# A change to a kernel

A Trainium2 kernel in Tile. Each change is traced through the code before it is run; then its result is given, and at the end why.

## The inputs

From the reference program:

~~~python
D_MODEL = 2048
BATCH = 1
SEQ = 512
DEPTH = 1
ATTN_WIDTH = D_MODEL // 2
ATTN_HEAD_DIM = 128
ATTN_HEADS = ATTN_WIDTH // ATTN_HEAD_DIM
DILATED_BRANCHES = ((128, 1), (512, 4), (2048, 16))
ROPE_THETA = 500000.0
ROPE_DIM = ATTN_HEAD_DIM // 4
HG_WIDTH = D_MODEL - ATTN_WIDTH
HG_EXPAND = 128
HG_HEADS = HG_WIDTH // HG_EXPAND
HG_CHUNK = 64
MIX_WIDTH = ATTN_WIDTH + HG_WIDTH
IN_COLS = 3 * ATTN_WIDTH + 4 * HG_WIDTH
D_FF = 4 * D_MODEL
N_MOD = 6
EPS = 1e-6
kernel_name = 'hybrid_dilated_attn_hgrn2_block'
_drawn_inputs = setup_inputs
def setup_inputs(seed: int = 0) -> dict:
    key = jax.random.key(seed)
    ks = jax.random.split(key, 20)
    f32 = jnp.float32
    nrm = lambda k, shape, scale: jax.random.normal(k, shape, f32) * scale
    gain = lambda k, shape: 1.0 + 0.05 * jax.random.normal(k, shape, f32)
    x = jax.random.normal(ks[0], (BATCH, SEQ, D_MODEL), f32)
    c = jax.random.normal(ks[1], (BATCH, D_MODEL), f32)
    positions = (jnp.arange(SEQ, dtype=jnp.int32)[None, :]
                 + jax.random.randint(ks[2], (BATCH, 1), 0, 4096, dtype=jnp.int32))
    return {
        'x': x,
        'c': c,
        'positions': positions,
        'norm1_w': gain(ks[3], (DEPTH, D_MODEL)),
        'w_ada': nrm(ks[4], (DEPTH, D_MODEL, N_MOD * D_MODEL), 0.5 * D_MODEL ** -0.5),
        'b_ada': nrm(ks[5], (DEPTH, N_MOD * D_MODEL), 0.02),
        'w_in': nrm(ks[6], (DEPTH, D_MODEL, IN_COLS), D_MODEL ** -0.5),
        'q_norm_w': gain(ks[7], (DEPTH, ATTN_HEAD_DIM)),
        'k_norm_w': gain(ks[8], (DEPTH, ATTN_HEAD_DIM)),
        'attn_out_norm_w': gain(ks[9], (DEPTH, ATTN_WIDTH)),
        'hg_lb_logits': nrm(ks[10], (DEPTH + 1, HG_WIDTH), 0.5),
        'hg_norm_w': gain(ks[11], (DEPTH, HG_EXPAND)),
        'w_out': nrm(ks[12], (DEPTH, MIX_WIDTH, D_MODEL), MIX_WIDTH ** -0.5),
        'norm2_w': gain(ks[13], (DEPTH, D_MODEL)),
        'w_ff1': nrm(ks[14], (DEPTH, D_MODEL, D_FF), D_MODEL ** -0.5),
        'w_ff2': nrm(ks[15], (DEPTH, D_FF, D_MODEL), D_FF ** -0.5),
    }
def setup_inputs(seed=0):
    import zlib
    import numpy as np
    out = dict(_drawn_inputs(seed))
    spreads = {}
    factors = {'norm1_w': 4.863,
     'q_norm_w': 8.0,
     'k_norm_w': 8.0,
     'attn_out_norm_w': 31.162,
     'hg_lb_logits': 7.483,
     'hg_norm_w': 7.366,
     'norm2_w': 8.0}
    for name, (base, spread) in spreads.items():
        noise = np.random.default_rng([zlib.crc32(name.encode()), seed]).standard_normal(out[name].shape)
        drawn = base * np.exp(spread * noise) if base else spread * noise
        out[name] = __import__('jax').numpy.asarray(drawn.astype(out[name].dtype))
    for name, factor in factors.items():
        out[name] = (out[name] * factor).astype(out[name].dtype)
    return out
~~~

## The kernel

This version passes the check below. Parts that the changes do not touch are left out, as marked.

~~~python
from contextlib import ExitStack
import concourse.bass as bass
import concourse.tile as tile
from concourse import mybir
from concourse._compat import with_exitstack
from concourse.masks import make_identity
F32 = mybir.dt.float32
F32R = mybir.dt.float32r
I32 = mybir.dt.int32
AF = mybir.ActivationFunctionType
ALU = mybir.AluOpType
AX = mybir.AxisListType
P = 128
D = 2048
S = 512
NK = D // P
NT = S // P
AH = 8
HH = 8
DH = 128
FF = 4 * D
EPS = 1e-6
MAGIC = 12582912.0
# ... lines 24 to 27 left out
NLEV = 6
QS = float(DH) ** -0.5
def _split(nc, pool, src, n=512, eng=None, scale=None):
    hi = pool.tile([P, 512], F32R, name="whi", tag="whi")[:, 0:n]
    lo = pool.tile([P, 512], F32R, name="wlo", tag="wlo")[:, 0:n]
    if scale is None:
        nc.scalar.copy(hi, src)
        _split.low = (eng or nc.vector).tensor_tensor(lo, src, hi.bitcast(F32), op=ALU.subtract)
    else:
        nc.scalar.activation(hi, src, AF.Copy, scale=scale)
        _split.low = nc.vector.scalar_tensor_tensor(lo, src, scale, hi.bitcast(F32), op0=ALU.mult, op1=ALU.subtract)
    return hi, lo
@with_exitstack
def hybrid_block(ctx, tc, x, c, positions, norm1_w, w_ada, b_ada, w_in, q_norm_w, k_norm_w,
# ... lines 42 to 48 left out
    win_v = w_in[0].rearrange("(k p) n -> p k n", p=P)
# ... lines 50 to 52 left out
    const = ctx.enter_context(tc.tile_pool(name="const", bufs=1))
    pw = ctx.enter_context(ExitStack())
    wr = pw.enter_context(tc.tile_pool(name="wr", bufs=4))
    pa = ctx.enter_context(ExitStack())
    ca = pa.enter_context(tc.tile_pool(name="ca", bufs=1))
    dr = ctx.enter_context(tc.tile_pool(name="dr", bufs=1, space=bass.MemoryType.DRAM))
    ps = ctx.enter_context(tc.tile_pool(name="ps", bufs=4, space=bass.MemoryType.PSUM))
    def bank(name, tag="bg"):
        return ps.tile([P, 512], F32, name=name, tag=tag)
    ident = const.tile([P, P], F32, name="ident")
    make_identity(nc, ident)
    mhalf = const.tile([P, 32], F32, name="mhalf")
    pool.memset(mhalf, -0.5)
    sc = const.tile([P, NK], F32, name="sc")
    dve.memset(sc, 0.0)
    act.activation(sc, sc, AF.Sigmoid)
    crow = ca.tile([P, P], F32, name="crow", tag="rows")
# ... lines 70 to 74 left out
    n1c = const.tile([P, NK], F32, name="n1c")
    dve.tensor_copy(n1c, ps_c[:, NK:2 * NK])
    bcol = const.tile([P, 96], F32, name="bcol")
# ... lines 78 to 80 left out
    rows = ca.tile([P, P], F32, name="rows", tag="rows")
    pool.memset(rows, 0.0)
    posi = ca.tile([NT, P], I32, name="posi")
# ... lines 84 to 88 left out
    cols = const.tile([P, 48], F32, name="cols")
    n2c, aoc, hgc, posc = cols[:, 0:16], cols[:, 16:24], cols[:, 40:41], cols[:, 44:48]
    rw = ca.tile([P, 2, 32], F32, name="rw")
    wcol = ca.tile([P, 2], F32, name="wcol")
# ... lines 93 to 96 left out
    lnc_sb = ca.tile([P, 512], F32, name="lnc_sb")
    pool.dma_start(lnc_sb, lnc)
    hgm = ca.tile([P, NLEV, 32], F32, name="hgm")
    pool.dma_start(hgm, hgmask.rearrange("p (l t) -> p l t", t=32))
    ifq = ca.tile([P, 16], F32, name="ifq")
    pool.dma_start(ifq, inv_freq.broadcast_to([P, 16]))
    asked, marks = [None], []
    def gemv(view, vec, col0, n=512, early=False):
        accs = [(work("acc") if early else gv.tile([P, 512], F32, name="acc"))[:, 0:n] for _ in range(2)]
        nk = 512 // n
        for k0 in range(0, NK, nk):
            raw = slot("araw") if early else gv.tile([P, 512], F32, name="araw", bufs=4)
# ... lines 109 to 120 left out
    def run_all(g):
        for _ in g:
            pass
        return gemv.acc
    def to_cols(accs, dst):
        nb = accs[0].shape[1] // P
        parts = 1 if nb == 4 else 2
        if parts == 1:
            dve.tensor_tensor(accs[0], accs[0], accs[1], op=ALU.add)
        yield
        pc = bank("pc")
        for j in range(nb):
            for u in range(parts):
                c = (j * parts + u) * P
                pe.transpose(pc[:, c:c + P], accs[u][:, j * P:(j + 1) * P], ident)
        for j in range(nb):
            c = pc[:, j * parts * P:(j + 1) * parts * P]
            act.activation(c, c, AF.Copy, accum_out=dst[:, j:j + 1])
    g1c = const.tile([P, NK], F32, name="g1c")
    s1c = const.tile([P, NK], F32, name="s1c")
    g2c = const.tile([P, NK], F32, name="g2c")
    s2c = const.tile([P, NK], F32, name="s2c")
    gcol = const.tile([P, NK], F32, name="gcol")
    def mod_cols(kind, b, dst, nw, n=512, early=False):
        for _ in gemv(ada_v, sc, kind * D + b * n, n, early):
            yield
        nb = n // P
        d = dst[:, b * nb:(b + 1) * nb]
        yield from to_cols(gemv.acc, d)
        dve.tensor_tensor(d, d, bcol[:, kind * NK + b * nb:kind * NK + (b + 1) * nb], op=ALU.add)
        if nw is not None:
            mod_cols.last = dve.scalar_tensor_tensor(d, d, 1.0, nw[:, b * nb:(b + 1) * nb], op0=ALU.add, op1=ALU.mult)
        yield
    def mod_rows(kind, dst, lag=3):
        col = gcol
        for b in range(4):
            yield from mod_cols(kind, b, col, None)
        for _ in range(lag):
            yield
        pr = bank("pr")
        pe.transpose(pr[0:NK, 0:P], col, ident)
        row = work("row")
        act.copy(row[0:NK, 0:P], pr[0:NK, 0:P])
        nc.sync.dma_start(dst.rearrange("o (r p) -> (o r) p", p=P), row[0:NK, 0:P])
        yield
    evacuated = []
    def load_w(view, k0, c0, n=512, eng=None, ahead=True, raws=None, behind=False, cast_behind=False, gain=None):
        with tc.high_priority() if ahead else ExitStack():
            raw = wr.tile([P, 2, n], F32, name="wraw", tag="raw", bufs=4)
            with tc.issue_after(marks[-3].ins) if behind else ExitStack():
                nc.sync.dma_start(raw, view[:, k0:k0 + 2, c0:c0 + n])
            if raws is not None:
                raws[:] = [raw[:, 0], raw[:, 1]]
            with tc.issue_after(evacuated[0].ins) if cast_behind and evacuated else ExitStack():
                return [_split(nc, wr, raw[:, j], n, eng if j else None, None if gain is None else gain[:, k0 + j:k0 + j + 1])
                        for j in range(2)]
    def tok_mm(banks, hi, lo, whi, wlo, first, last):
        for ti in range(NT):
            ts = slice(ti * P, (ti + 1) * P)
            pe.matmul(banks[ti], lhsT=hi[:, ts], rhs=whi, start=first, stop=False)
            pe.matmul(banks[ti], lhsT=hi[:, ts], rhs=wlo, start=False, stop=False)
            pe.matmul(banks[ti], lhsT=lo[:, ts], rhs=whi, start=False, stop=last)
    def ch_mm(banks, hi, lo, whi, wlo, first, last):
        for j in range(len(banks)):
            js = slice(j * P, (j + 1) * P)
            pe.matmul(banks[j], lhsT=whi[:, js], rhs=hi, start=first, stop=False)
            pe.matmul(banks[j], lhsT=whi[:, js], rhs=lo, start=False, stop=False)
            pe.matmul(banks[j], lhsT=wlo[:, js], rhs=hi, start=False, stop=last)
    def rstd_of(dst, ss, n, inv_n):
        dve.tensor_scalar(dst, ss, inv_n, EPS, op0=ALU.mult, op1=ALU.add)
        pool.tensor_tensor(dst, dst, mhalf[:, 0:n], op=ALU.pow)
    io = pa.enter_context(tc.tile_pool(name="io", bufs=30))
    pk = ctx.enter_context(ExitStack())
    gv = pk.enter_context(tc.tile_pool(name="gv", bufs=2))
    wk = pk.enter_context(tc.tile_pool(name="wk", bufs=8))
    atp = pk.enter_context(tc.tile_pool(name="atp", bufs=1))
    sm = pk.enter_context(tc.tile_pool(name="sm", bufs=4))
    edge = ctx.enter_context(tc.tile_pool(name="edge", bufs=1, side="right"))
    edge.tile([P, 24], F32, name="edge_pad")
    ph1 = ctx.enter_context(ExitStack())
    ph0 = ctx.enter_context(ExitStack())
    hp1 = ph1.enter_context(tc.tile_pool(name="hp1", bufs=1, side="right"))
    hp0 = ph0.enter_context(tc.tile_pool(name="hp0", bufs=1, side="right"))
    def slot(name, dt=F32):
        return io.tile([P, 512], dt, name=name, tag="io")
    def work(name, dt=F32):
        return wk.tile([P, 512], dt, name=name, tag="wk")
    def pair(i):
        return [(hp0, hp1)[i % 2].tile([P, S], F32R, name=f"{c}{i}", tag=f"{c}{i}") for c in ("hi", "lo")]
    def split_to(hl, src):
        act.copy(hl[0], src)
        dve.tensor_tensor(hl[1], src, hl[0].bitcast(F32), op=ALU.subtract)
# ... lines 213 to 215 left out
    def first_groups(c_f, c_q, before, after):
        bt = [bank("prj", tag="mm") for _ in range(4)]
        bc = [bank("prc") for _ in range(2)]
        for k0 in range(0, NK, 2):
            before(k0)
            wt = load_w(win_v, k0, c_f, ahead=False, gain=g1c)
            wc = load_w(win_v, k0, c_q, 256, None, ahead=False, gain=g1c)
            for j in range(2):
                k = k0 + j
                ch_mm(bt, hhi[k], hlo[k], *wt[j], k == 0, k == NK - 1)
                ch_mm(bc, hhi[k], hlo[k], *wc[j], k == 0, k == NK - 1)
            after(k0)
        return bt, bc
    shift_done, behind = set(), []
    def shift_gen(b):
        yield from mod_cols(0, b, s1c, None, 512, True)
        shift_done.add(b)
    def shift_block(k0):
        behind.extend((k0, k0 + 1))
        for _ in range(8):
            bg_step()
        while k0 == NK - 2 and len(shift_done) < 4:
            bg_step()
        for k in [k for k in behind if k // 4 in shift_done]:
            shifted(k)
            behind.remove(k)
    def shifted(k):
        for d in (hhi[k], xnT[k]):
            act.activation(d, xnT[k], AF.Identity, scale=g1c[:, k:k + 1], bias=s1c[:, k:k + 1])
        dve.tensor_tensor(hlo[k], xnT[k], hhi[k].bitcast(F32), op=ALU.subtract)
    bgw = []
    def bg_step():
        while bgw:
            try:
                return next(bgw[0])
            except StopIteration:
                bgw.pop(0)
    tasks = []
    def tick(n=1):
        for _ in range(n):
            while tasks:
                try:
                    next(tasks[0])
                    break
                except StopIteration:
                    tasks.pop(0)
    owed = [0.0]
    def project(c0, mm, rate=1.85, after=None):
        banks = [bank("prj", tag="mm") for _ in range(4)]
        for k0 in range(0, NK, 2):
# ... lines 266 to 280 left out
    def split_mix():
        if len(mixp) == NK or mix[korder[len(mixp)]] is None:
            return False
        mixp.append(pair(len(mixp)))
        split_to(mixp[-1], mix[korder[len(mixp) - 1]])
        return True
    def split_early(k):
        if k >= 8 and len(mixp) < k - 1:
            split_mix()
    def evac(banks, name):
        ts = []
        for ti in range(NT):
            t = slot(name)
            with tc.high_priority():
                evacuated[:] = [act.copy(t, banks[ti])]
            ts.append(t)
        return ts
    def qk_norm(ts, i, rs):
        for ti in range(NT):
            jk = wk.tile([P, 512], F32, name="jk", tag="ev", bufs=2)
# ... lines 301 to 305 left out
            r = sm.tile([P, 4, 4, 16], F32, name="rot", bufs=2)
# ... lines 307 to 322 left out
    def qk(c0, name, i):
        ts = evac(project(c0, tok_mm), name)
        rs = sm.tile([P, NT, 4], F32, name=f"rs{i}", bufs=2)
        bgw.insert(0, qk_norm(ts, i, rs))
        return ts if i else (ts, rs)
    def attention(qr, ks, vs):
        qs, rsq = qr
        place = {3: (0, 0), 2: (1, 0), 0: (1, 384), 1: (2, 0)}
        def heads_t(h):
            tT = []
            for i, src in enumerate((qs, ks)):
                pt = bank("ptq")
                for ti in range(NT):
                    pe.transpose(pt[:, ti * P:(ti + 1) * P], src[ti][:, h * DH:(h + 1) * DH], ident)
                t = work("qT")
                act.activation(t, pt, AF.Copy, scale=wcol[:, i:i + 1])
                tT.append(t)
            return tT
        def scores(h, qT, kT):
            lsum = sm.tile([P, NT], F32, name="lsum")
            m = sm.tile([P, NT], F32, name="m")
# ... lines 344 to 373 left out
        def values(h, p_sb, lsum):
            hs = slice(h * DH, (h + 1) * DH)
            po = bank("po")
            for ti in range(NT):
                b, o = place[ti]
                for sj in range(ti + 1):
                    pe.matmul(po[:, ti * P:(ti + 1) * P], lhsT=p_sb[b][:, o + sj * P:o + (sj + 1) * P],
                              rhs=vs[sj][:, hs], start=sj == 0, stop=sj == ti)
            dve.reciprocal(lsum, lsum)
            for ti in range(NT):
                dve.tensor_scalar(qs[ti][:, hs], po[:, ti * P:(ti + 1) * P], lsum[:, ti:ti + 1], None, op0=ALU.mult)
# ... lines 385 to 400 left out
    def attention_norm(aos):
        ssa = sm.tile([P, NT, 2], F32, name="ssa", bufs=1)
        ra = sm.tile([P, NT], F32, name="ra", bufs=1)
        for ti in range(NT):
            for u in range(2):
                jk = wk.tile([P, 512], F32, name="jk", tag="ev", bufs=2)
                act.activation(jk, aos[u][ti], AF.Square, accum_out=ssa[:, ti, u:u + 1])
        dve.tensor_reduce(ra, ssa, axis=AX.X, op=ALU.add)
# ... lines 409 to 413 left out
    def attention_out(aos):
        for u in range(2):
            for h in range(4):
                to_mix(u * 4 + h, aos[u], slice(h * DH, (h + 1) * DH), aoc[:, u * 4 + h:u * 4 + h + 1])
                yield
    def to_mix(k, src, hs, wcol):
        pt = bank("ptm")
        for ti in range(NT):
            pe.transpose(pt[:, ti * P:(ti + 1) * P], src[ti][:, hs], ident)
        mix[k] = slot("mix")
        act.activation(mix[k], pt, AF.Identity, scale=wcol)
    at_bufs = []
    def forget(hd, src, f, bias=0.0):
        act.activation(f, src, AF.Sigmoid, bias=bias)
        dve.tensor_scalar(f, f, omlb[:, hd:hd + 1], lb[:, hd:hd + 1], op0=ALU.mult, op1=ALU.add)
    def hgrn_q(ht):
# ... lines 430 to 436 left out
        for q in qs:
            sg = wk.tile([P, 512], F32, name="sg", tag="ev", bufs=2)
# ... lines 439 to 442 left out
    def blocks32(dst, lhs, rhs):
        for b in range(16):
            r0 = (b % 4) * 32
            bs = slice(b * 32, b * 32 + 32)
            pe.matmul(dst[r0:r0 + 32, (b // 4) * 32:(b // 4) * 32 + 32], lhsT=lhs[:, bs], rhs=rhs[:, bs],
                      start=True, stop=True)
    def hgrn_head(h, f, q, vs, ss, lead):
        hs = slice(h * DH, (h + 1) * DH)
        AT = at_bufs[h % 2]
        far_sb = atp.tile([P, 6, P], F32, name="far_sb")
# ... lines 453 to 455 left out
        near = sm.tile([P, 4, 32], F32, name="near", bufs=2)
        def level(L):
            with tc.high_priority(offset=400):
                return level_ops(L)
# ... lines 460 to 476 left out
        def masked(src, l0, nl):
            mt = work("mt")[:, 0:nl * P].rearrange("p (l b t) -> p l b t", l=nl, t=32)
            for l in range(nl):
                dve.tensor_tensor(mt[:, l], src[:, l], hgm[:, l0 + l:l0 + l + 1].broadcast_to([P, 4, 32]), op=ALU.mult)
            if nl == 4:
                dve.tensor_tensor(mt[:, 0:2], mt[:, 0:2], mt[:, 2:4], op=ALU.add)
            return mt
# ... lines 484 to 536 left out
        for u in range(2):
            pe.matmul(pE[:, u * 256:(u + 1) * 256], lhsT=z256[:, u * P:(u + 1) * P], rhs=z256[:, 256:512], start=True, stop=True)
        act.copy(far_sb[:, 2:6].rearrange("p b t -> p (b t)"), pE)
        yield
        if h == 2:
            yield
        tile_of = {(i, i): AT[:, i] for i in range(4)}
        for i, at in enumerate(((0, 1), (2, 3), (0, 2), (0, 3), (1, 2), (1, 3))):
            tile_of[at] = far_sb[:, i]
        po = bank("pho")
        for ti in range(NT):
            for sj in range(ti + 1):
                pe.matmul(po[:, ti * P:(ti + 1) * P], lhsT=tile_of[(sj, ti)], rhs=vs[sj][:, hs],
                          start=sj == 0, stop=sj == ti)
        act.copy(f, po)
        for ti in range(NT):
            t = slice(ti * P, (ti + 1) * P)
            act.activation(q[:, t], f[:, t], AF.Square, accum_out=ss[:, h, ti:ti + 1])
        yield
    def hgrn(fs, qs, vs, rs, lead=0):
        ss = sm.tile([P, 4, NT], F32, name="hss", bufs=2)
        for h in range(4):
            yield from hgrn_head(h, fs[h], qs[h], vs, ss, 0 if h else lead)
        rstd_of(rs.rearrange("p t h -> p (t h)"), ss.rearrange("p t h -> p (t h)"), 16, 1.0 / DH)
    def hg_gate(ht):
        gb = project(6144 + ht * 512, tok_mm, after=split_early if ht else None)
        gs = []
        for ti in range(NT):
            g = slot("gg")
            with tc.high_priority():
                evacuated[:] = [act.copy(g, gb[ti])]
            gs.append(g)
        for g in gs:
            sg = wk.tile([P, 512], F32, name="sg", tag="ev", bufs=2)
            act.activation(sg, g, AF.Tanh, scale=0.5)
            dve.tensor_scalar(sg, sg, 0.5, 0.5, op0=ALU.mult, op1=ALU.add)
            dve.tensor_tensor(g, g, sg, op=ALU.mult)
        return gs
    def hg_out(ht, gs, os_, rs):
        def normed(h):
            hs = slice(h * DH, (h + 1) * DH)
            for ti in range(NT):
                dve.scalar_tensor_tensor(gs[ti][:, hs], os_[h][:, ti * P:(ti + 1) * P], rs[:, h, ti:ti + 1],
                                         gs[ti][:, hs], op0=ALU.mult, op1=ALU.mult)
        def turned(h):
            to_mix(8 + ht * 4 + h, gs, slice(h * DH, (h + 1) * DH), hgc)
# ... lines 583 to 602 left out
    gate1 = dr.tile([1, D], F32, name="gate1")
    gate2 = dr.tile([1, D], F32, name="gate2")
# ... lines 605 to 608 left out
    for i in range(2):
        at = ca.tile([P, 4, P], F32, name=f"AT{i}")
        pool.memset(at, 0.0)
        at_bufs.append(at)
    def keep(banks, name, scale=1.0):
        ts = []
        for b in banks:
            t = slot(name)
            act.activation(t, b, AF.Copy, scale=scale)
            ts.append(t)
        return ts
    def shift_through(col0):
        yield from gemv(win_v, s1c, col0, early=col0 < 4096 + 512)
        col = sm.tile([P, 8], F32, name="scol", bufs=2)
        yield from to_cols(gemv.acc, col[:, 0:4])
        for h in range(4):
            if col0 == 3072:
                dve.tensor_scalar(col[:, 4 + h:5 + h], col[:, h:h + 1], QS, None, op0=ALU.mult)
                sg = wk.tile([P, 512], F32, name="sg", tag="ev", bufs=2)
                act.activation(sg, hq0[h], AF.Sigmoid, scale=1.0 / QS, bias=col[:, h:h + 1])
                dve.scalar_tensor_tensor(hq0[h], hq0[h], col[:, 4 + h:5 + h], sg, op0=ALU.add, op1=ALU.mult)
            else:
                f, hd = ((f0, h), (f1, 4 + h))[(col0 - 4096) // 512]
                forget(hd, f[h], f[h], col[:, h:h + 1])
        yield
    def first_stage(c_f, c_q):
        order = mybir.EngineType
        with tc.manual_schedule(engines={order.PE, order.SP, order.Activation, order.DVE}):
            return first_steps(c_f, c_q)
    def first_steps(c_f, c_q):
        scz = slot("scz").rearrange("p (k m) -> p k m", m=32)
        rbc = work("rbc")
        pool.memset(scz, 0.0)
        xs = [[slot("xs") for _ in range(4)] for _ in range(NT)]
        ssx = sm.tile([P, NT, 4], F32, name="ssx", bufs=1)
        rx = sm.tile([P, NT], F32, name="rx", bufs=1)
        xT, raws, wraws, accs, parts = [], {}, {}, {}, {}
        on_pe = (0, 1, 3, 5)
        def fetch_block(b):
            raws[b] = []
            for p in range(8):
                raw = gv.tile([P, 512], F32, name="araw", bufs=4) if p % 4 == 3 else slot("araw")
                raw = raw.rearrange("p (k n) -> p k n", n=256)
                asked[0] = nc.sync.dma_start(raw, ada_v[:, 2 * p:2 * p + 2, D + b * 256:D + (b + 1) * 256])
                raws[b].append(raw)
        def fetch_pair(k0):
            wraws[k0] = []
            for c, n in ((c_f, 512), (c_q, 256)):
                raw = wr.tile([P, 2, n], F32, name="wraw", tag="raw", bufs=4)
                asked[0] = nc.sync.dma_start(raw, win_v[:, k0:k0 + 2, c:c + n])
                wraws[k0].append(raw)
        def split_w(k):
            parts[k] = [_split(nc, wr, raw[:, k % 2], raw.shape[2], None, g1c[:, k:k + 1]) for raw in wraws[k - k % 2]]
        def split_x(ks):
            for k in ks:
                hl = pair(k)
                hhi.append(hl[0])
                hlo.append(hl[1])
                split_to(hl, xT[k])
        def squares(q):
            for ti in range(NT):
                jk = work("jk")
                with tc.issue_after(sc_ready.ins), tc.issue_after(sig_ready.ins):
                    if ti == NT - 1:
                        dve.tensor_tensor_reduce(jk, xs[ti][q], xs[ti][q], op0=ALU.mult, op1=ALU.add, scale=1.0, scalar=0.0,
                                                 accum_out=ssx[:, ti, q:q + 1])
                    else:
                        act.activation(jk, xs[ti][q], AF.Square, accum_out=ssx[:, ti, q:q + 1])
        def turn_x(q):
            for j in range(4):
                pt = bank("ptx", tag="mm")
                for ti in range(NT):
                    pe.transpose(pt[:, ti * P:(ti + 1) * P], xs[ti][q][:, j * P:(j + 1) * P], ident)
                t = slot("xT")
                dve.tensor_copy(t, pt)
                xT.append(t)
        def summed(b, rounds):
            if b not in accs:
                accs[b] = bank("gp")
            for r in rounds:
                for j in range(4):
                    k = 4 * r + j
                    pe.matmul(accs[b][32 * j:32 * j + 32, 0:256], lhsT=scz[:, k], rhs=raws[b][k // 2][:, k % 2],
                              start=r == 0, stop=r == 3)
        def summed_out(b):
            t = work("acc")[:, 0:256]
            act.copy(t, accs[b][:, 0:256])
            pc = bank("pc")
            for j in range(2):
                pe.transpose(pc[:, j * P:(j + 1) * P], t[:, j * P:(j + 1) * P], ident)
            dve.tensor_reduce(g1c[:, 2 * b:2 * b + 2], pc[:, 0:256].rearrange("p (j a m) -> p j a m", j=2, m=32)[:, :, :, 0],
                              axis=AX.X, op=ALU.add)
            finish_scale(b)
        def finish_scale(b):
            d = g1c[:, 2 * b:2 * b + 2]
            dve.tensor_tensor(d, d, bcol[:, NK + 2 * b:NK + 2 * b + 2], op=ALU.add)
            mod_cols.last = dve.scalar_tensor_tensor(d, d, 1.0, n1c[:, 2 * b:2 * b + 2], op0=ALU.add, op1=ALU.mult)
        def gathered(b):
            accs[b] = [work("acc")[:, 0:256] for _ in range(2)]
            for k in range(NK):
                raw, acc = raws[b][k // 2][:, k % 2], accs[b][k % 2]
                if k < 2:
                    dve.tensor_scalar(acc, raw, sc[:, k:k + 1], None, op0=ALU.mult)
                else:
                    dve.scalar_tensor_tensor(acc, raw, sc[:, k:k + 1], acc, op0=ALU.mult, op1=ALU.add)
        def gathered_out(b):
            for _ in to_cols(accs[b], g1c[:, 2 * b:2 * b + 2]):
                pass
            finish_scale(b)
        def token_scale():
            pr = bank("prow")
            for ti in range(NT):
                pe.transpose(pr[:, ti * P:(ti + 1) * P], rx[:, ti:ti + 1].broadcast_to([P, P]), ident)
            act.copy(rbc, pr)
        def scale_x(ks):
            for k in ks:
                dve.tensor_tensor(xT[k], xT[k], rbc, op=ALU.mult)
        for q in range(4):
            for ti in range(NT):
                asked[0] = nc.sync.dma_start(xs[ti][q], x_t[:, ti, q * 512:(q + 1) * 512])
        for q in range(4):
            squares(q)
            turn_x(q)
            if q == 0:
                dve.tensor_copy(scz[:, :, 0], sc)
                fetch_block(0)
                fetch_pair(0)
            if q:
                split_x((2 * q - 2, 2 * q - 1))
        fetch_block(1)
        fetch_pair(2)
        summed(0, range(4))
        summed_out(0)
        split_w(0)
        dve.tensor_reduce(rx, ssx, axis=AX.X, op=ALU.add)
        rstd_of(rx, rx, NT, 1.0 / D)
        split_w(1)
        fetch_block(2)
        bt = [bank("prj", tag="mm") for _ in range(4)]
        bc = [bank("prc") for _ in range(2)]
        def dense(k, between=None):
            fine, coarse = parts.pop(k)
            first, last = k == 0, k == NK - 1
            for n, (hs, w) in enumerate(((hhi, 0), (hlo, 0), (hhi, 1))):
                for banks, ws in ((bt, fine), (bc, coarse)):
                    for j in range(len(banks)):
                        pe.matmul(banks[j], lhsT=ws[w][:, j * P:(j + 1) * P], rhs=hs[k], start=first and n == 0,
                                  stop=last and n == 2)
                if n == 1 and between:
                    between()
        def next_scale(b):
            if b in on_pe:
                summed_out(b)
            elif b < 8:
                gathered_out(b)
        for k0 in range(0, NK, 2):
            b = k0 // 2 + 1
            if k0 + 4 < NK:
                fetch_pair(k0 + 4)
            if b + 2 < 8:
                fetch_block(b + 2)
            if 2 * b + 4 < NK:
                split_x((2 * b + 4, 2 * b + 5))
            if b < 8 and b not in on_pe:
                gathered(b)
            dense(k0)
            if b in on_pe:
                summed(b, range(4))
            if k0 == 0:
                token_scale()
            elif k0 < NK - 2 and b in on_pe:
                scale_x(range(k0, k0 + 4))
            elif k0 == NK - 2:
                scale_x((0, 1, 2, 3))
            dense(k0 + 1, lambda: next_scale(b))
            for k in (k0 + 2, k0 + 3):
                if k < NK:
                    split_w(k)
        scale_x(range(12, NK))
        xnT[:] = xT
        for _ in range(16):
            bg_step()
        return bt, bc, rbc
    def staggered(a, b, n_a, n_b):
        for g, n in ((a, n_a), (b, n_b)):
            for _ in range(n):
                next(g)
                yield
        yield from a
        yield from b
    bgw.append(staggered(shift_through(4096), shift_through(3072), NK + 1, 6))
    xnT = []
    bt, bc, rbc = first_stage(4096, 3072)
    f0 = keep(bt, "f")
    hq0 = keep(bc, "gq", QS)
    for t in f0 + hq0:
        pool.tensor_tensor(t, t, rbc, op=ALU.mult)
    with tc.issue_after(mod_cols.last.ins):
        posf = ca.tile([NT, P], F32, name="posf")
        dve.tensor_copy(posf, posi)
        ps_v = bank("ps_v")
        pe.transpose(ps_v[:, 0:P], rows, ident)
        pe.transpose(ps_v[:, P:P + NT], posf, ident[0:NT, 0:NT])
        dve.tensor_copy(cols[:, 0:41], ps_v[:, 0:41])
        dve.tensor_copy(posc, ps_v[:, P:P + NT])
        lbm = ca.tile([P, 8], F32, name="lbm")
        lbe = ca.tile([P, 16], F32, name="lbe")
        lb = ca.tile([P, 8], F32, name="lb")
        omlb = ca.tile([P, 8], F32, name="omlb")
# ... lines 818 to 826 left out
        rot_w = ca.tile([P, 2, 4, NT, 16], F32, name="rot_w")
        cosT, sinT = (work(n)[:, 0:NT * 16].rearrange("p (t f) -> p t f", f=16) for n in ("cosT", "sinT"))
        rp = work("rp")
        ang, rem, half, co = (rp[:, i * 64:(i + 1) * 64] for i in range(4))
        for ti in range(NT):
# ... lines 832 to 855 left out
        for i in range(2):
            for j, (tab, h) in enumerate(((cosT, 0), (sinT, 1), (cosT, 1), (sinT, 0))):
                w = rw[:, i:i + 1, h * 16:(h + 1) * 16].broadcast_to([P, NT, 16])
                pool.tensor_tensor(rot_w[:, i, j], tab, w, op=ALU.mult)
    bt, bc = first_groups(4096 + 512, 3072 + 256, lambda k0: None, shift_block)
    f1 = keep(bt, "f")
    hq0 += keep(bc, "gq", QS)
    for t in f1 + hq0[2:]:
        pool.tensor_tensor(t, t, rbc, op=ALU.mult)
    later.insert(0, shift_through(4096 + 512))
    ordered = ctx.enter_context(ExitStack())
    ordered.enter_context(tc.manual_schedule(engines={mybir.EngineType.PE}))
    hrs = [sm.tile([P, 4, NT], F32, name=f"hrs{i}", bufs=1) for i in range(2)]
# ... lines 869 to 871 left out
    bgw[:] = later
    tasks.append(hgrn(f0, hq0, hv0, hrs[0], 3))
    q0 = qk(0, "aq", 0)
    k0_ = qk(1024, "ak", 1)
# ... lines 876 to 878 left out
    hv1 = evac(project(5120 + 512, tok_mm), "gi")
    tasks.append(hgrn(f1, hq1, hv1, hrs[1]))
    q1 = qk(512, "aq", 0)
    k1 = qk(1024 + 512, "ak", 1)
# ... lines 883 to 885 left out
    tasks.append(attention_norm((q0[0], q1[0])))
    tasks.append(hg_out(0, gs, f0, hrs[0]))
    tasks.append(attention_out((q0[0], q1[0])))
    gs = hg_gate(1)
    tasks.append(hg_out(1, gs, f1, hrs[1]))
    while bgw:
        bg_step()
    def project_out(q, rate, after):
        banks = [bank("prj", tag="bg" if q % 2 and i < 2 else "mm") for i in range(4)]
        for i0 in range(0, NK, 2):
            for j, (whi, wlo) in enumerate(load_w(wout_v, korder[i0], q * 512, cast_behind=q == 0 and i0 == 2)):
                i = i0 + j
                while q == 0 and len(mixp) <= i:
                    if not split_mix():
                        tick()
                while q == 0 and split_mix():
                    pass
                tok_mm(banks, *mixp[i], whi, wlo, i == 0, i == NK - 1)
                tick(2 if q == 0 and i < 10 else 1)
                owed[0] += rate
                while owed[0] >= 1.0:
# ... lines 907 to 910 left out
    def nothing(i):
        pass
# ... lines 913 to 917 left out
    up = pw.enter_context(tc.tile_pool(name="up", bufs=1))
    xr = pw.enter_context(tc.tile_pool(name="xr", bufs=4))
    up_ = ctx.enter_context(ExitStack())
    gp = up_.enter_context(tc.tile_pool(name="gp", bufs=1))
    x1p = up_.enter_context(tc.tile_pool(name="x1p", bufs=1))
    gv = up_.enter_context(tc.tile_pool(name="gv2", bufs=2))
    wk = gv
    gate1_bc = gp.tile([P, D], F32, name="gate1_bc", tag="gate")
    for q in range(4):
        qs_ = slice(q * 512, (q + 1) * 512)
        nc.sync.dma_start(gate1_bc[:, qs_], gate1[:, qs_].broadcast_to([P, 512]))
    bgw.append(mod_rows(5, gate2, 7))
    x1 = [[x1p.tile([P, 512], F32, name=f"x1_{ti}_{q}") for q in range(4)] for ti in range(NT)]
    x1d = dr.tile([S, D], F32, name="x1d").rearrange("(t p) d -> p t d", p=P)
    ss2 = const.tile([P, NT, 4], F32, name="ss2")
    r2 = const.tile([P, NT], F32, name="r2")
    uT = [up.tile([P, S], F32, name=f"u{k}") for k in range(NK)]
    h2 = [None] * NK
    def x1_transposed(q, tag):
        for _ in range(3 if q < 3 else 2):
            yield
        for j in range(4):
            k = q * 4 + j
            pt = bank("pt2", tag=tag)
            for ti in range(NT):
                pe.transpose(pt[:, ti * P:(ti + 1) * P], x1[ti][q][:, j * P:(j + 1) * P], ident)
            act.activation(uT[k], pt, AF.Copy, scale=g2c[:, k:k + 1])
            yield
    def u_split(k):
        if k < 12:
            h2[k] = pair(k)
            split_to(h2[k], uT[k])
    def residual(q, banks):
        qs_ = slice(q * 512, (q + 1) * 512)
        with tc.high_priority():
            for ti in (2, 3, 0, 1) if q % 2 else range(NT):
                act.copy(x1[ti][q], banks[ti])
        for ti in range(NT):
            t = x1[ti][q]
            dve.tensor_tensor(t, t, gate1_bc[:, qs_], op=ALU.mult)
            dve.tensor_tensor(t, t, xin[ti], op=ALU.add)
            act.activation(xin[ti], t, AF.Square, accum_out=ss2[:, ti, q:q + 1])
            pool.dma_start(x1d[:, ti, qs_], t)
    for q in range(4):
        xin = []
        for ti in range(NT):
            t = xr.tile([P, 512], F32, name="xin", tag="x")
# ... lines 965 to 972 left out
    dve.tensor_reduce(r2, ss2, axis=AX.X, op=ALU.add)
    rstd_of(r2, r2, NT, 1.0 / D)
    def first_hidden():
        banks = [bank("f1") for _ in range(4)]
        accs = [gv.tile([P, 512], F32, name="acc") for _ in range(2)]
        rbc = gv.tile([P, 512], F32, name="rbc", bufs=1)
        raws = []
        for k0 in range(0, NK, 2):
# ... lines 981 to 1003 left out
        for j in range(4):
            r = xr.tile([P, 512], F32, name="relu", tag="x")
            dve.tensor_tensor(r, banks[j], rbc, op=ALU.mult)
            act.activation(r, r, AF.Relu, bias=bias[:, j:j + 1])
            yield r
    def h2_finish(k, rbc):
        dve.tensor_tensor(uT[k], uT[k], rbc, op=ALU.mult)
        act.activation(h2[k][0], uT[k], AF.Identity, bias=s2c[:, k:k + 1])
        act.activation(uT[k], uT[k], AF.Identity, bias=s2c[:, k:k + 1])
        dve.tensor_tensor(h2[k][1], uT[k], h2[k][0].bitcast(F32), op=ALU.subtract)
    def hidden(g):
        banks = [bank("f1", tag="mm" if g % 2 else "bg") for _ in range(4)]
        for k0 in range(0, NK, 2):
            for j, (whi, wlo) in enumerate(load_w(ff1_v, k0, g * 512)):
                k = k0 + j
                ch_mm(banks, *h2[k], whi, wlo, k == 0, k == NK - 1)
                if 2 <= k < 14:
                    tick()
        for j in range(4):
            r = xr.tile([P, 512], F32, name="relu", tag="x")
            act.activation(r, banks[j], AF.Relu)
            yield r
    NG = FF // 512
    FORMS = 7
    PLAIN = 4
    KG = 4
    def forms_in_dram(name, n, forms=FORMS):
        return [dr.tile([n * forms * P, 512], F32, name=f"{name}_{c}d").rearrange("(g i p) n -> g i p n", i=forms, p=P)
                for c in ("hi", "lo")]
    fparts, hparts = forms_in_dram("f", NG), forms_in_dram("h", KG, 8)
    def split_out(fs, a, b, stage, in_place, dst, behind=None):
        hi = stage()[:, 0:b - a]
        lo = fs[:, a:b].bitcast(F32R) if in_place else stage()[:, 0:b - a]
        act.copy(hi, fs[:, a:b])
        dve.tensor_tensor(lo, fs[:, a:b], hi.bitcast(F32), op=ALU.subtract)
        with tc.issue_after(behind[-1].ins) if behind else ExitStack():
            for d, t in zip(dst, (hi, lo)):
                pool.dma_start(d.rearrange("i p n -> p i n"), t.rearrange("p i a t -> p i (a t)").bitcast(F32))
    def make_forms(fs, dst, g, stage, in_place=False, behind=None):
        a21, a11, a22, a12, s1, s2, s4 = (fs[:, i] for i in range(FORMS))
        dve.tensor_tensor(s1, a21, a22, op=ALU.add)
        dve.tensor_tensor(a21, a11, a21, op=ALU.subtract)
        dve.tensor_tensor(s2, s1, a11, op=ALU.subtract)
        dve.tensor_tensor(s4, a12, s2, op=ALU.subtract)
        yield
        for a, b in ((0, 2), (2, 4), (4, 6), (6, 7)):
            split_out(fs, a, b, stage, in_place, [d[g, a:b] for d in dst], behind)
            yield
    def block(fs, j):
        return fs[:, j % 2 * 2:j % 2 * 2 + 2, j // 2]
    def halves(t):
        return t.rearrange("p (s t) -> p s t", t=256)
    def plain_forms():
        return stg.tile([P, FORMS, 2, 256], F32, name="fs", bufs=1)
    def plain_stage():
        return stg.tile([P, 2, 2, 256], F32R, name="part", bufs=5)
    def input_forms(u):
        xf = stg.tile([P, 4, 2, 256], F32, name="xf", bufs=1)
# ... lines 1062 to 1075 left out
    sm2 = const.tile([P, 4], F32, name="f1bias")
    st_ = ctx.enter_context(ExitStack())
    for g in range(PLAIN):
        rs = list(hidden(g) if g else first_hidden())
        if g == 0:
            up_.close()
            stg = st_.enter_context(tc.tile_pool(name="stg", bufs=1, reuse_waits="tile"))
# ... lines 1083 to 1096 left out
    for n, b in (("raw12", 4), ("spl3", 1), ("s15", 1), ("raw22", 4), ("spl1", 1), ("spl2", 1), ("s67", 1), ("raw21", 4),
                 ("fs2", 1), ("stA", 3), ("raw11", 4), ("spl0", 1), ("stB", 1), ("fp", 4)):
        pools[n] = ctx.enter_context(tc.tile_pool(name=n, bufs=b, reuse_waits="tile"))
        if n[0:2] in ("s1", "s6"):
            for i in n[1:3]:
                for t in range(2):
                    s_[int(i), t] = pools[n].tile([P, 512], F32, name=f"s{i}{t}")
# ... lines 1104 to 1107 left out
    NC = NG // KG
    def operand(src, c, i):
        if src is hparts and i in (4, 2):
# ... lines 1111 to 1113 left out
        for h in range(0, KG, 2):
            for o, d, n in zip(out_, src, "hl"):
                t = pools["fp"].tile([P, 2, 2, 256], F32R, name=f"F{n}")
# ... lines 1117 to 1122 left out
    def weights(view, g0, c0, order):
        w = {}
        second = ((1, 1), (0, 1)) if order[1] == 3 else ((0, 1), (1, 1))
        with tc.high_priority():
            for e, n in ((0, 0), *second, (1, 0)):
                for u in range(KG):
                    w[u, e, n] = raw = pools[f"raw{e + 1}{n + 1}"].tile([P, 2, 512], F32, name="raw2")
                    nc.sync.dma_start(raw, view[:, g0 + u, e, :, c0 + n * 512:c0 + (n + 1) * 512])
        return w
    split_done, cast_done, loads = [], [], []
    def sum_of(dst, a, b, first, tie):
        with tc.issue_after(split_done[7 if first else -2].ins) if first or tie else ExitStack():
            dve.tensor_tensor(dst, a, b, op=ALU.subtract)
    def part(i, u, w, first, tie):
# ... lines 1137 to 1146 left out
        hi = pools[f"spl{u}"].tile([P, 2, 512], F32R, name="vhi")
        lo = pools[f"spl{u}"].tile([P, 2, 512], F32R, name="vlo")
        cast_done.append(act.copy(hi, src))
        split_done.append(dve.tensor_tensor(lo, src, hi.bitcast(F32), op=ALU.subtract))
        return hi, lo
    def product(i, src, c, ws, tag, by_tile, nxt):
        banks = [bank("f2", tag=tag) for _ in range(2)]
        fh, fl = operand(src, c, i)
        ahead = []
        def mm(u, whi, wlo, ts_):
            for a in range(2):
                for t in ts_:
                    ts = slice(t * P, (t + 1) * P)
                    first, end = u + a == 0, u + a == KG
                    pe.matmul(banks[t], lhsT=fh[u][a][:, ts], rhs=whi[:, a], start=first, stop=False)
                    pe.matmul(banks[t], lhsT=fh[u][a][:, ts], rhs=wlo[:, a], start=False, stop=False)
                    pe.matmul(banks[t], lhsT=fl[u][a][:, ts], rhs=whi[:, a], start=False, stop=end)
# ... lines 1164 to 1176 left out
    def stage():
        staged[0] += 1
        return pools["stB" if staged[0] % 4 == 0 else "stA"].tile([P, 2, 2, 256], F32R, name="part2")
    def turn(b, n, cs):
        fs = pools["fs2"].tile([P, FORMS, 2, 256], F32, name="fs2")
# ... lines 1182 to 1210 left out
    def turned(*a):
        tasks.append(turn(*a))
        while len(tasks) > 1:
            tick()
        tick()
    def after(cs):
        return {1: cs[5], 5: cs[6], 6: cs[1], 7: cs[7]}
    def gated(y, q, r, n, t):
        d = sums[r, n, t]
        dve.tensor_tensor(y, y, gates[q][:, n], op=ALU.mult)
        dve.tensor_tensor(d, d, y, op=ALU.add)
    def place(q, r, n, t):
        return slice(2 - 2 * r + t, 3 - 2 * r + t), slice(q * 1024 + n * 512, q * 1024 + (n + 1) * 512)
    def residual_in(q):
        if not gates:
            t = pools["fs2"].tile([P, FORMS, 2, 256], F32, name="gate2", tag="fs2")
            gates.extend(t[:, 2 * i:2 * i + 2].rearrange("p i a t -> p i (a t)") for i in range(2))
        act.dma_start(gates[q], gate2[:, q * 1024:(q + 1) * 1024].rearrange("o (n c) -> o n c", n=2)
                      .broadcast_to([P, 2, 512]))
        yield
        for (r, n, t), d in sums.items():
            ti, cs = place(q, r, n, t)
            act.dma_start(d, x1d[:, ti, cs].rearrange("p o n -> p (o n)"))
            yield
    def store(q, r, n, t):
        ti, cs = place(q, r, n, t)
        nc.sync.dma_start(o_t[:, ti, cs].rearrange("p o n -> p (o n)"), sums[r, n, t])
    def finish(q, i, t, b):
        A = {j: accs7[j, t] for j in order}
# ... lines 1240 to 1264 left out
    def part_of(item):
        stage_, blk, j, i = item
        if j == 0:
            part_of.w = weights(ff1_s, 0, blk * 1024, order_of(item)) if stage_ == 1 else \
                weights(ff2_s, blk[1] * KG, blk[0] * 1024, order)
        w, first = part_of.w, blk == PLAIN // 2
        def call(u):
            with tc.high_priority() if first and j < 2 else ExitStack():
                return part(i, u, w, first, stage_ == 1)
        return call
    def order_of(item):
        return first_order if item[1] == PLAIN // 2 else order
# ... lines 1277 to 1283 left out
    for item, following in zip(items, items[1:] + [None]):
# ... lines 1285 to 1288 left out
        if item == (2, (0, 0), 0, 1):
# ... lines 1290 to 1292 left out
            late = ctx.enter_context(tc.tile_pool(name="late", bufs=1, side="right", reuse_waits="tile"))
            accs7 = {(i, t): late.tile([P, 512], F32, name=f"a{i}{t}") for i in (3, 4, 2) for t in range(2)}
            accs7 |= {(i, t): ts[t] for i, ts in after(cs).items() for t in range(2)}
            sums = {(r, n, t): late.tile([P, 512], F32, name=f"d{r}{n}{t}")
# ... lines 1297 to 1330 left out
_INS = ['x', 'c', 'positions', 'norm1_w', 'w_ada', 'b_ada', 'w_in', 'q_norm_w', 'k_norm_w', 'attn_out_norm_w',
        'hg_lb_logits', 'hg_norm_w', 'w_out', 'norm2_w', 'w_ff1', 'w_ff2']
_OUTS = [((1, S, D), 'float32')]
def _constants():
# ... lines 1335 to 1352 left out
    return {"lnc": lnc, "hgmask": np.tile(m, (4, 1)), "inv_freq": inv}
def _program(arrays):
    import concourse.bacc as bacc
    nc = bacc.Bacc("TRN2", target_bir_lowering=False, num_devices=1)
    args = [nc.dram_tensor(n, a.shape, mybir.dt.from_np(a.dtype), kind="ExternalInput").ap()
            for n, a in arrays.items()]
    args.append(nc.dram_tensor("out_0_dram", _OUTS[0][0], F32, kind="ExternalOutput").ap())
    with tile.TileContext(nc, schedule_with_timeline_sim=True) as tc:
        hybrid_block(tc, *args)
    return nc
def kernel(**inputs):
    import numpy as np
    from concourse.bass_utils import run_bass_kernel_spmd
    arrays = {f"in_{n}_dram": np.ascontiguousarray(inputs[n]) for n in _INS}
    arrays.update({f"in_{n}_dram": np.ascontiguousarray(a) for n, a in _constants().items()})
    nc = _program(arrays)
    r = run_bass_kernel_spmd(nc, [arrays], core_ids=[0])
    return r.results[0]["out_0_dram"]
~~~

## The check

Each version is built for the chip and then run in the instruction-level simulator with its race detector on. The run must end, and the outputs must be finite and agree with the reference within bounds. A version can fail by a data race, a semaphore race, a deadlock, NaN or inf, wrong values, a read of memory that it has not written, or a refusal by the build. The simulator fills memory that was never written with NaN and refuses most reads of bytes that still belong to an earlier tile. Tile gives a tile its slot at its first write; tiles of one tag take their slots in the order in which the code first writes them, while other ready work may be reordered; a deadlock over slots is found when the kernel is built.

## Change 1, to the kernel above

~~~diff
--- before.py
+++ after.py
@@ -637,12 +637,11 @@
             return first_steps(c_f, c_q)
     def first_steps(c_f, c_q):
         scz = slot("scz").rearrange("p (k m) -> p k m", m=32)
-        rbc = work("rbc")
         pool.memset(scz, 0.0)
         xs = [[slot("xs") for _ in range(4)] for _ in range(NT)]
         ssx = sm.tile([P, NT, 4], F32, name="ssx", bufs=1)
         rx = sm.tile([P, NT], F32, name="rx", bufs=1)
-        xT, raws, wraws, accs, parts = [], {}, {}, {}, {}
+        raws, wraws, accs, parts = {}, {}, {}, {}
         on_pe = (0, 1, 3, 5)
         def fetch_block(b):
             raws[b] = []
@@ -655,7 +654,7 @@
             wraws[k0] = []
             for c, n in ((c_f, 512), (c_q, 256)):
                 raw = wr.tile([P, 2, n], F32, name="wraw", tag="raw", bufs=4)
-                asked[0] = nc.sync.dma_start(raw, win_v[:, k0:k0 + 2, c:c + n])
+                pool.dma_start(raw, win_v[:, k0:k0 + 2, c:c + n])
                 wraws[k0].append(raw)
         def split_w(k):
             parts[k] = [_split(nc, wr, raw[:, k % 2], raw.shape[2], None, g1c[:, k:k + 1]) for raw in wraws[k - k % 2]]
@@ -664,7 +663,7 @@
                 hl = pair(k)
                 hhi.append(hl[0])
                 hlo.append(hl[1])
-                split_to(hl, xT[k])
+                split_to(hl, xnT[k])
         def squares(q):
             for ti in range(NT):
                 jk = work("jk")
@@ -674,14 +673,19 @@
                                                  accum_out=ssx[:, ti, q:q + 1])
                     else:
                         act.activation(jk, xs[ti][q], AF.Square, accum_out=ssx[:, ti, q:q + 1])
-        def turn_x(q):
-            for j in range(4):
-                pt = bank("ptx", tag="mm")
-                for ti in range(NT):
-                    pe.transpose(pt[:, ti * P:(ti + 1) * P], xs[ti][q][:, j * P:(j + 1) * P], ident)
-                t = slot("xT")
-                dve.tensor_copy(t, pt)
-                xT.append(t)
+        def scale_x(q, on_act):
+            for ti in range(NT):
+                if ti in on_act:
+                    act.activation(xs[ti][q], xs[ti][q], AF.Copy, scale=rx[:, ti:ti + 1])
+                else:
+                    dve.tensor_scalar(xs[ti][q], xs[ti][q], rx[:, ti:ti + 1], None, op0=ALU.mult)
+        def turn_x(q, j, tag="bg"):
+            pt = bank("ptx", tag=tag)
+            for ti in range(NT):
+                pe.transpose(pt[:, ti * P:(ti + 1) * P], xs[ti][q][:, j * P:(j + 1) * P], ident)
+            t = slot("xnT")
+            (dve.tensor_copy if q == 1 else act.copy)(t, pt)
+            xnT.append(t)
         def summed(b, rounds):
             if b not in accs:
                 accs[b] = bank("gp")
@@ -715,35 +719,35 @@
             for _ in to_cols(accs[b], g1c[:, 2 * b:2 * b + 2]):
                 pass
             finish_scale(b)
-        def token_scale():
-            pr = bank("prow")
-            for ti in range(NT):
-                pe.transpose(pr[:, ti * P:(ti + 1) * P], rx[:, ti:ti + 1].broadcast_to([P, P]), ident)
-            act.copy(rbc, pr)
-        def scale_x(ks):
-            for k in ks:
-                dve.tensor_tensor(xT[k], xT[k], rbc, op=ALU.mult)
         for q in range(4):
             for ti in range(NT):
                 asked[0] = nc.sync.dma_start(xs[ti][q], x_t[:, ti, q * 512:(q + 1) * 512])
         for q in range(4):
             squares(q)
-            turn_x(q)
             if q == 0:
                 dve.tensor_copy(scz[:, :, 0], sc)
-                fetch_block(0)
-                fetch_pair(0)
-            if q:
-                split_x((2 * q - 2, 2 * q - 1))
-        fetch_block(1)
-        fetch_pair(2)
-        summed(0, range(4))
-        summed_out(0)
-        split_w(0)
         dve.tensor_reduce(rx, ssx, axis=AX.X, op=ALU.add)
         rstd_of(rx, rx, NT, 1.0 / D)
+        for b in range(3):
+            fetch_block(b)
+        for k0 in (0, 2):
+            fetch_pair(k0)
+        scale_x(0, (0, 1))
+        summed(0, (0, 1))
+        turn_x(0, 0, "mm")
+        turn_x(0, 1, "mm")
+        split_x((0,))
+        scale_x(1, ())
+        summed(0, (2, 3))
+        summed_out(0)
+        turn_x(0, 2, "mm")
+        turn_x(0, 3, "mm")
+        for j in range(4):
+            turn_x(1, j, "mm")
+        split_w(0)
+        split_x((1,))
         split_w(1)
-        fetch_block(2)
+        split_x((2, 3))
         bt = [bank("prj", tag="mm") for _ in range(4)]
         bc = [bank("prc") for _ in range(2)]
         def dense(k, between=None):
@@ -763,32 +767,32 @@
                 gathered_out(b)
         for k0 in range(0, NK, 2):
             b = k0 // 2 + 1
+            if b + 2 < 8:
+                fetch_block(b + 2)
             if k0 + 4 < NK:
                 fetch_pair(k0 + 4)
-            if b + 2 < 8:
-                fetch_block(b + 2)
-            if 2 * b + 4 < NK:
-                split_x((2 * b + 4, 2 * b + 5))
+            if k0 in (0, 4):
+                scale_x(2 + k0 // 4, range(NT))
+            if 0 < k0 < NK - 2:
+                split_x((k0 + 2, k0 + 3))
             if b < 8 and b not in on_pe:
                 gathered(b)
             dense(k0)
             if b in on_pe:
                 summed(b, range(4))
-            if k0 == 0:
-                token_scale()
-            elif k0 < NK - 2 and b in on_pe:
-                scale_x(range(k0, k0 + 4))
-            elif k0 == NK - 2:
-                scale_x((0, 1, 2, 3))
+            if k0 in (2, 6):
+                turn_x(2 + k0 // 6, 0)
+                turn_x(2 + k0 // 6, 1)
             dense(k0 + 1, lambda: next_scale(b))
+            if k0 in (2, 6):
+                turn_x(2 + k0 // 6, 2)
+                turn_x(2 + k0 // 6, 3)
             for k in (k0 + 2, k0 + 3):
                 if k < NK:
                     split_w(k)
-        scale_x(range(12, NK))
-        xnT[:] = xT
         for _ in range(16):
             bg_step()
-        return bt, bc, rbc
+        return bt, bc
     def staggered(a, b, n_a, n_b):
         for g, n in ((a, n_a), (b, n_b)):
             for _ in range(n):
@@ -798,11 +802,9 @@
         yield from b
     bgw.append(staggered(shift_through(4096), shift_through(3072), NK + 1, 6))
     xnT = []
-    bt, bc, rbc = first_stage(4096, 3072)
+    bt, bc = first_stage(4096, 3072)
     f0 = keep(bt, "f")
     hq0 = keep(bc, "gq", QS)
-    for t in f0 + hq0:
-        pool.tensor_tensor(t, t, rbc, op=ALU.mult)
     with tc.issue_after(mod_cols.last.ins):
         posf = ca.tile([NT, P], F32, name="posf")
         dve.tensor_copy(posf, posi)
@@ -860,8 +862,6 @@
     bt, bc = first_groups(4096 + 512, 3072 + 256, lambda k0: None, shift_block)
     f1 = keep(bt, "f")
     hq0 += keep(bc, "gq", QS)
-    for t in f1 + hq0[2:]:
-        pool.tensor_tensor(t, t, rbc, op=ALU.mult)
     later.insert(0, shift_through(4096 + 512))
     ordered = ctx.enter_context(ExitStack())
     ordered.enter_context(tc.manual_schedule(engines={mybir.EngineType.PE}))
~~~

### Trace

1. Hunks in order.
   - `rbc` (tag `wk`) and `xT` go.
   - `fetch_pair` moves from `nc.sync` to `pool.dma_start` and no longer sets `asked[0]`.
   - `split_x` reads `xnT[k]`.
   - `turn_x(q)` becomes `turn_x(q, j, tag)`, writing `xnT` from `io`. A new `scale_x(q, on_act)` scales `xs` in place by `rx`.
   - `token_scale` and the old `scale_x` go.
   - The prologue is reordered: four `squares`, then `rx`, three blocks, two pairs, and interleaved `scale_x`, `summed`, `turn_x`, `split_x`.
   - The loop fetches the block before the pair, scales quarters 2 and 3, and turns them in `bg` banks.
   - The returned `rbc` and both `pool.tensor_tensor(t, t, rbc, ...)` loops go.

2. Is the arithmetic still the same? Before, tokens were scaled after projection by `rbc`. Now `xs[ti][q]` has tokens on partitions, and `rx[:, ti:ti + 1]` is a [P, 1] scalar per token, so scaling before the transpose gives the normalised x. `f0`, `hq0`, `f1` then need no `rbc`, and `shifted` reads an already scaled `xnT`. The values agree.

3. Is `rx` ready? `ssx` columns are all written by the four `squares` calls, `tensor_reduce` sums them, and `rstd_of` applies the power on `pool`. Tile orders the in-place accesses. Each `scale_x` comes after this. `act.activation(..., AF.Copy, scale=rx[...])` and `dve.tensor_scalar` with a pointer scalar are legal SBUF operations. This closes.

4. Are the `xnT` indices present before `split_x`? The prologue appends 0 to 7 and splits 0, then 1, then 2 and 3. At k0=2, 4 and 5 are split and 8 to 11 appended (`2 + 2 // 6` is 2). At k0=4, 6 and 7 are split. At k0=6, 8 and 9 are split and quarter 3 is appended as 12 to 15. At k0=12, 14 and 15 are split. `scale_x` covers quarter 2 at k0=0 and quarter 3 at k0=4, ahead of their turns. Every index exists in time, and `xnT = []` stands before the call.

5. Are `fetch_pair` and its tag sound? Tag `raw` has 4 buffers, and pairs 0 and 2 take four tiles. Pair 4 at k0=0 waits for `split_w(0)` and `split_w(1)`, which precede it. A plain fp32 load on the `pool` queue is legal, and Tile supplies the semaphore. How `gemv` uses `asked` is partly left out; nothing is inferred from it.

6. PSUM banks: tag `mm` has 4. The eight prologue turns each use one and free it by a copy, and the four `prj` banks follow. In the loop, `bg` holds two `prc` banks, leaving two for `ptx`, `pc` and `gp`. At k0=2 and k0=6, b is 2 and 4, neither on PE, so no `gp` bank is live there. No bank count fails by itself, provided the copies that free the banks can run.

7. Can those copies run? The `io` pool has `bufs=30`, unchanged. Slots by first write in code order:
   - `scz` takes 1 and `xs` takes 16, giving 17.
   - A block has eight raws. Those with `p % 4 == 3` (p=3 and 7) sit in `gv`, and six sit in `io`.
   - Block 0 brings 23, block 1 brings 29, and block 2 needs six more, for a demand of 35.
   - After block 2 in code order come `xnT` 0 and `xnT` 1, for a demand of 37.

8. Which releases can occur before `xnT` 1 is written? `summed(0, (0, 1))` reads k 0 to 7, raws p=0..3, so three `io` slots return. With the one free slot, block 2 gets p=0, 1, 2 and 4. PE then does the transposes of `turn_x(0, 0, "mm")` and `turn_x(0, 1, "mm")` into two of four `mm` banks without waiting for copies. Next `summed(0, (2, 3))` reads raws p=4..7 and returns three more `io` slots. Two go to block 2's p=5 and p=6, and the third goes to `xnT` 0. That is six releases against 37 tiles: 31 live against 30 slots. `xnT` 1 has none.

9. Is there another release? `scz` is read by every later `summed`. Block 1 is first consumed by `summed(1, ...)` in the loop, and block 2 later still. The `xs[ti][0]` tiles are read by all four `turn_x(0, j)` calls, so none is released before the transposes of `turn_x(0, 3, "mm")`. Quarters 1 to 3 are turned later still. The in-place `scale_x` frees nothing. So the next release needs `turn_x(0, 3)` on PE.

10. Can PE reach it? Before `turn_x(0, 2)` and `turn_x(0, 3)`, the code has `summed_out(0)`: `act.copy(t, accs[b][:, 0:256])`, then `pe.transpose(pc[...], t[...], ident)`. The whole stage is under `tc.manual_schedule(engines={order.PE, order.SP, order.Activation, order.DVE})`, so Activation and PE follow the written order. On Activation the copy of `turn_x(0, 1)` (q is 0, so `act.copy`) precedes the `summed_out(0)` copy. The chain is: the `xnT` 1 copy waits for a slot; the slot waits for the `turn_x(0, 3)` transposes; those wait behind the `pc` transposes; those wait for `t`; and `t` waits behind the `xnT` 1 copy. The cycle closes.

11. Could the count be one too high? The same method applied to the earlier code serves as a check. There, 17 plus 4 `xT` plus 6 for block 0 is 27. Each later `turn_x` finds three free slots, and its four transposes per tile all precede `summed_out`. Its fourth copy needs `xs[.][q - 1]`, already released by the previous quarter's turn. After four quarters, `scz`, 16 `xT` and block 0 make 23, and block 1 makes 29. Block 2 comes after `summed(0, range(4))` has freed six, giving 29 again. The earlier order fits with one slot to spare, while the new one pulls block 2 ahead of both the `summed` and any `xs` release.

12. Could `gv` relieve it? Its four `araw` buffers hold p=3 and 7 of blocks 0 and 1. Block 2's p=3 and p=7 reuse block 0's after rounds 1 and 3. They neither block nor add `io` slots.

13. Weighing: scaling, indices, operands and banks hold. The one fault is in the `io` slots, and it is independent of timing: 37 first writes with six possible releases against 30 slots, under a fixed order on PE and Activation. The forecast is that the build finds a slot deadlock at the second `xnT` tile. The remaining doubt is only whether the builder could hand out `io` slots or order Activation otherwise than written.

Verdict before the run: it deadlocks (chance of passing: 7 in 100).

### Result

The version deadlocked.

~~~text
DeadlockException: Deadlock detected!
Tile wraw_454 (needed by I-455, InstDMACopy from kernel.py::657) is waiting for a slot of tag 'raw' of pool 'wr' (bufs=4); all of that tag's slots are held by wraw_303, wraw_305, wraw_307, wraw_309.
Tile xnT_336 (needed by I-337, InstTensorCopy from kernel.py::687) is waiting for a slot of tag 'io' of pool 'io' (bufs=30); all of that tag's slots are held by araw_271, araw_273, araw_275, araw_279, araw_281, araw_283, araw_287, araw_289, araw_291, araw_295, araw_297, araw_299, scz_183, xnT_329, xs_185, xs_186, xs_187, xs_188, xs_189, xs_190, xs_191, xs_192, xs_193, xs_194, xs_195, xs_196, xs_197, xs_198, xs_199, xs_200.
If the tiles on a line above must be live at the same time, raise bufs= for their tag or give some of them another tag.
  line 1368, in kernel: nc = _program(arrays)
  line 1360, in _program: with tile.TileContext(nc, schedule_with_timeline_sim=True) as tc:
~~~

## Trying a fix

Steps 7 to 10 found it: `xnT_336` is the second `xnT`; twelve `araw`, sixteen `xs`, `scz_183` and `xnT_329` hold all 30 `io` slots. `wraw_454` waits behind that stall. The same slip recurs at k0=2 and 6: `fetch_block(b + 2)` before the turns makes xnT[9] and xnT[13] a thirty-first.

~~~diff
--- before.py
+++ after.py
@@ -729,5 +729,5 @@
         dve.tensor_reduce(rx, ssx, axis=AX.X, op=ALU.add)
         rstd_of(rx, rx, NT, 1.0 / D)
-        for b in range(3):
+        for b in range(2):
             fetch_block(b)
         for k0 in (0, 2):
@@ -745,4 +745,5 @@
         for j in range(4):
             turn_x(1, j, "mm")
+        fetch_block(2)
         split_w(0)
         split_x((1,))
@@ -768,6 +769,4 @@
         for k0 in range(0, NK, 2):
             b = k0 // 2 + 1
-            if b + 2 < 8:
-                fetch_block(b + 2)
             if k0 + 4 < NK:
                 fetch_pair(k0 + 4)
@@ -788,4 +787,6 @@
                 turn_x(2 + k0 // 6, 2)
                 turn_x(2 + k0 // 6, 3)
+            if b + 2 < 8:
+                fetch_block(b + 2)
             for k in (k0 + 2, k0 + 3):
                 if k < NK:
~~~

Two blocks make 29, and `summed(0, ...)` frees six before the third turn. After quarter 1, 23 are live and block 2 makes 29. Each iteration then frees six raws before its turns or fetch, so fetched blocks again end at 29. No storage is added. The remaining risk is a bank or `wk` cycle that the first stall hid: two free `bg` banks must alternate between `ptx` and `pc`, which the written order allows. Chance of passing: 84 in 100.

The patched version passed the check.

The pass confirms that the prologue count fits and that the patched order has no `bg` bank or `wk` cycle; the patched version was not run on a chip. The patch cures the fault. It gives up fetching block 2 before the turns and, at k0=2 and 6, later blocks ahead of `dense(k0)`. The loop's count is recounted from printed lines, and no run tested that hunk alone. At k0=0, 4 and 8 nothing turns, so there the move is not needed.

## Why change 1 failed

The rule is from the message and the check's description: a tile waits for a free slot of its tag, and first writes follow code order. The wait never ends if the next release stands behind the blocked copy under `tc.manual_schedule`. Before the change, each quarter's turns released its `xs` tiles, and block 2 came only after `summed(0, range(4))`.

On a chip. The build stops while the instructions are being ordered, so no program exists and nothing reaches a chip.

The trace in hindsight. Steps 7 to 10 decided it. Step 11 is false in "Each later `turn_x` finds three free slots": once `xs[.][q - 1]` is released, 23 are live and seven are free. Its totals of 23 and 29 stand. The result settles step 13's doubt about the builder handing out slots or ordering Activation otherwise. Step 13 names "The one fault"; the same count over the loop, which the trace did not make, also exceeds 30 at k0=2 and k0=6. Step 5 left the use of `asked` in the left-out part of `gemv` alone; the finding did not rest on it.

To carry over. When a change moves prefetches ahead of the work that frees slots of the same tag, count live tiles at each first write in code order, in the prologue and in the loop, and check whether the next release stands behind the blocked write on an engine whose order is fixed.
